# A change to a kernel

A Trainium2 kernel in raw Bass. Each change is traced through the code before it is run; then its result is given, and at the end why.

## The inputs

From the reference program:

~~~python
D_MODEL = 1024
BATCH = 1
SEQ = 1024
DEPTH = 1
HEAD_DIM = 64
N_SB_HEADS = 6
DIL_GROUPS = ((128, 1), (512, 4), (2048, 16))
HG = 2
N_DIL_HEADS = HG * len(DIL_GROUPS)
N_X_HEADS = 4
N_MEM = 256
D_FF = 2816
N_BUCKETS = 32
MAX_DISTANCE = 2048
Q_BLOCK = 128
EPS = 1e-6
N_BRANCH = 3
SB_W = N_SB_HEADS * HEAD_DIM
DIL_W = N_DIL_HEADS * HEAD_DIM
DIL_OUT_W = HG * HEAD_DIM
X_W = N_X_HEADS * HEAD_DIM
IN_COLS = 3 * SB_W + 3 * DIL_W + X_W + N_BRANCH * D_MODEL
kernel_name = "hybrid_gated_stickbreak_dilated_memory_macaron"
_drawn_inputs = setup_inputs
def setup_inputs(seed: int = 0) -> dict:
    key = jax.random.key(seed)
    ks = jax.random.split(key, 24)
    f32 = jnp.float32
    def w(k, shape, fan_in, mult=1.0):
        return jax.random.normal(k, shape, f32) * (mult * fan_in ** -0.5)
    def gain(k, shape):
        return 1.0 + 0.05 * jax.random.normal(k, shape, f32)
    return {
        "x": jax.random.normal(ks[0], (BATCH, SEQ, D_MODEL), f32),
        "mem": jax.random.normal(ks[1], (BATCH, N_MEM, D_MODEL), f32),
        "rel_bias": 0.2 * jax.random.normal(ks[2], (N_BUCKETS, N_DIL_HEADS), f32),
        "ffn1_norm": gain(ks[3], (DEPTH, D_MODEL)),
        "ffn1_w_gu": w(ks[4], (DEPTH, D_MODEL, 2 * D_FF), D_MODEL),
        "ffn1_w_down": w(ks[5], (DEPTH, D_FF, D_MODEL), D_FF),
        "mix_norm": gain(ks[6], (DEPTH, D_MODEL)),
        "mem_norm": gain(ks[7], (DEPTH, D_MODEL)),
        "w_in": w(ks[8], (DEPTH, D_MODEL, IN_COLS), D_MODEL),
        "w_mem_kv": w(ks[9], (DEPTH, D_MODEL, 2 * X_W), D_MODEL),
        "dil_q_gain": gain(ks[10], (DEPTH, HEAD_DIM)),
        "dil_k_gain": gain(ks[11], (DEPTH, HEAD_DIM)),
        "x_q_gain": gain(ks[12], (DEPTH, HEAD_DIM)),
        "x_k_gain": gain(ks[13], (DEPTH, HEAD_DIM)),
        "w_br_sb": w(ks[14], (DEPTH, SB_W, D_MODEL), SB_W),
        "w_br_dil": w(ks[15], (DEPTH, DIL_OUT_W, D_MODEL), DIL_OUT_W),
        "w_br_x": w(ks[16], (DEPTH, X_W, D_MODEL), X_W),
        "w_out": w(ks[17], (DEPTH, D_MODEL, D_MODEL), D_MODEL),
        "ffn2_norm": gain(ks[18], (DEPTH, D_MODEL)),
        "ffn2_w_gu": w(ks[19], (DEPTH, D_MODEL, 2 * D_FF), D_MODEL),
        "ffn2_w_down": w(ks[20], (DEPTH, D_FF, D_MODEL), D_FF),
    }
def setup_inputs(seed=0):
    import zlib
    import numpy as np
    out = dict(_drawn_inputs(seed))
    spreads = {}
    factors = {'rel_bias': 26.037,
     'ffn1_norm': 2.728,
     'mem_norm': 8.0,
     'dil_q_gain': 8.0,
     'dil_k_gain': 8.0,
     'x_q_gain': 8.0,
     'x_k_gain': 8.0,
     'ffn2_norm': 3.089}
    for name, (base, spread) in spreads.items():
        noise = np.random.default_rng([zlib.crc32(name.encode()), seed]).standard_normal(out[name].shape)
        drawn = base * np.exp(spread * noise) if base else spread * noise
        out[name] = jnp.asarray(drawn.astype(out[name].dtype))
    for name, factor in factors.items():
        out[name] = (out[name] * factor).astype(out[name].dtype)
    return out
~~~

## The kernel

This version passes the check below. Parts that the changes do not touch are left out, as marked.

~~~python
from contextlib import ExitStack
import numpy as np
import concourse.bass as bass
from concourse import mybir
P = 128
D = 1024
S = 1024
DT = D // P
FF = 2816
FT = FF // P
MEM = 256
MB = MEM // P
# ... lines 13 to 43 left out
    c = MERGE.index((m, b))
    return 3 if c < FILL else c % 4 if c < FILL + 2 else (c + 2) % 4
def merge_free(m, b):
    c, pair = MERGE.index((m, b)), merge_pair(m, b)
    return max((i + 1 for i in range(c) if merge_pair(*MERGE[i]) == pair), default=0)
def merge_unit(m, b):
    if b < 3:
        return U_MERGE + 3 * m + b if m < 2 else U_MERGE + 4 * m + b
    return U_MERGE + 6 + m if m < 2 else U_MERGE + 4 * m + 3
DIL = ((128, 1), (512, 4), (2048, 16))
RES, NAT = 3 * P, 2 * P
DN = 32
TOE = 1408
TOE_KINDS = ((2, 0, 8, 256, 0), (1, 0, 8, 256, 256), (1, -4, 8, 256, 512), (1, 4, 8, 256, 768), (0, 128, 1, 384, 1024))
BIAS_AT = ((0, 0, P), (1, P, P), (2, 2 * P, P), (0, 3 * P, P), (3, 4 * P, P), (1, 5 * P, P), (4, 6 * P, 2 * P))
BIAS_W = 8 * P
F32 = mybir.dt.float32
F32R = mybir.dt.float32r
ALU = mybir.AluOpType
ACT = mybir.ActivationFunctionType
AX = mybir.AxisListType
PROJ = [("norm", MEM), ("norm", MEM), ("turn", MEM), ("turn", MEM)]
PROJ += [("copy", S), ("copy", S), ("turn", S)]
PROJ += [("norm", S)] * 6 + [("turn", S)] * 2
PR_SB, PR_DIL = 4, 7
def count_before(kinds, n):
    return sum(k in kinds for k, _ in PROJ[:n])
def aux_before(n):
    return count_before(("norm", "turn"), n)
# ... lines 73 to 79 stand in the diff
def sb_step(s):
    p, i = divmod(s, PAIR_STEPS)
    c, j = (1, 7 - i) if i < 8 else (0, 11 - i)
    return p, c, j, max(j * P - 512 * c, 0)
def chain_first(s):
    return s % PAIR_STEPS in (0, 8)
def chain_last(s):
    return s % PAIR_STEPS in (7, 11)
def chains_before(s):
    return sum(chain_last(i) for i in range(s))
BESIDE = 9
assert 4 * BESIDE == SB_STEPS
def beside_unit(b):
    return U_SB + 3 + b
def beside_half(s):
    return s // 2
def half_done(s):
    return s // 2 if s % 2 and s >= 0 else None
def is_v(half):
    return half is not None and half // 2 % 3 == 2
def xq_at(s):
    return (s - 28) // 2 if s >= 28 and s % 2 == 0 else None
def is_qk(half):
    return half is not None and half < 12 and half // 2 % 3 < 2
def halves_before(half, kind):
    return sum(kind(i) for i in range(half))
def layer(nc, x, mem, weights, gains, head_gains, rel_bias, consts, onehot, out):
    ctx = ExitStack()
    with ctx:
# ... lines 109 to 214 left out
        ln_done, rstd_done, newton = sem("ln_done"), sem("rstd_done"), sem("newton")
# ... lines 216 to 219 left out
        pr_copied, pr_sq_done = sem("pr_copied"), sem("pr_sq_done")
        pr_aux, pr_ln, pr_rstd, pr_newton, pr_final = (sem(f"pr_{n}") for n in ("aux", "ln", "rstd", "newton", "final"))
# ... lines 222 to 228 left out
        xq_square, xq_sums, xq_kept, xq_ln, xq_rstd, xq_newton, xq_final = (
            sem(f"xq_{n}") for n in ("square", "sums", "kept", "ln", "rstd", "newton", "final"))
# ... lines 231 to 244 left out
        def after(eng, s, value):
            if not isinstance(value, int) or value > 0:
                eng.wait_ge(s, value)
        def at_turn(k, i, step=BODY):
            return k if i is None else step * i + k
# ... lines 250 to 257 left out
        def proj_dest(n):
# ... lines 259 to 262 left out
            if n < PR_DIL:
                return pr_x[n - PR_SB][:, :] if n < PR_SB + 2 else sb_v[0][:, :, :]
            if n < PR_DIL + 6:
                return d_qk[:, n - PR_DIL, :]
            return v_dil(n - PR_DIL - 5)[:, :, :]
        def proj_gain(n):
            return 3 if n < 2 else 2 if n < PR_DIL else 0 if n < PR_DIL + 3 else 1
# ... lines 270 to 294 left out
        def is_residue(n):
            return n >= PR_DIL and ((n - PR_DIL) % 3 > 0 or n >= PR_DIL + 6)
# ... lines 297 to 314 left out
        def _(sp):
            sp.dma_start(rel[0:32, :], rel_bias).then_inc(rel_in, 16)
            sp.dma_start(ident, consts[:, 0, :]).then_inc(ident_in, 16)
            sp.dma_start(g_raw[:], gains).then_inc(gain_in, 16)
            for k in range(DT):
                sp.dma_start(x_nat[:, k], x[:, k * P:(k + 1) * P].rearrange("(b p) c -> p b c", p=P)).then_inc(x_in[k], 16)
                if k < NRAW:
                    sp.dma_start(raw[:, k, :], weights[k]).then_inc(raw_in[k], 16)
            sp.dma_start(m_nat[:], mem.rearrange("(b p) d -> p b d", p=P)).then_inc(mem_in, 16)
            sp.dma_start(cst[:, 1:7, :], consts[:, 1:7, :]).then_inc(cst_in, 16)
            sp.dma_start(hg_raw[:], head_gains).then_inc(hgain_in, 16)
            with sp.Fori(1, UNITS // NRAW) as i:
                for r in range(NRAW):
                    sp.wait_ge(split_done, NRAW * i + r - NRAW + 1)
                    sp.dma_start(raw[:, r, :], weights[bass.ds(NRAW * i + r, 1)].rearrange("a p n -> p (a n)")
                                 ).then_inc(raw_in[r], 16)
            for m in range(DT):
                sp.wait_ge(y_ready, m + 1)
                sp.dma_start(out[:, m * P:(m + 1) * P].rearrange("(b p) c -> p b c", p=P),
                             y_nat[:, :, m * P:(m + 1) * P]).then_inc(y_out, 16)
            sp.wait_ge(y_out, 16 * DT)
        @block.gpsimd
        def _(pool):
            def square_sums(r):
                for k in range(1, DT):
                    pool.wait_ge(sq_done, DT * r + k + 1)
                    if k > 1:
                        pool.wait_ge(acc_done, (DT - 1) * r + k - 1)
                    nc.gpsimd.tensor_tensor(acc[:], acc[:], sq[:, k % 2, :], ALU.add).then_inc(acc_done, 1)
# ... lines 344 to 349 stand in the diff
                    src = bass.AP(toe_keep.tensor, hh * P * TOE + TOE_KINDS[kind][4] + P - 1, [[TOE - 1, P], [1, w]])
                    pool.dma_start(bias[:, hh, c:c + w], src).then_inc(bias_in[hh], 16)
            pool.wait_ge(d_exp, DN // 2)
            for kind in range(2):
                for hh in range(2):
                    pool.dma_start(d_st_keep[kind, hh].rearrange("(b p) -> p b", p=P), d_st[:, kind, 1, hh, :],
                                   allow_slow_non_contiguous=True).then_inc(d_st_out, 16)
            pool.wait_ge(d_st_out, 64)
            pool.dma_start(d_st0[:], d_st_keep.rearrange("k h (p c) -> p k h c", c=8)).then_inc(d_st_in, 16)
            pool.wait_ge(d_factor, 2)
            pool.dma_start(d_f_keep.rearrange("g h (p c) -> p g h c", c=8), d_f[:]).then_inc(d_f_out, 16)
            pool.wait_ge(d_f_out, 16)
            for hh in range(2):
                pool.dma_start(d_fB[hh * HD:(hh + 1) * HD, :, :],
                               d_f_keep[:, hh, :].unsqueeze(0).to_broadcast([HD, 2, S])).then_inc(d_f_in, 16)
            square_sums(2)
        @block.scalar
        def _(act):
            def split_hi(k, i=None):
                if i is None and k >= UNITS:
                    return
                act.wait_ge(raw_in[k % NRAW], 16 * (at_turn(k // NRAW, i, BODY // NRAW) + 1))
                after(act, unit_done, at_turn(k, i) - NW + 1)
                nc.scalar.activation(w_hi[:, k % NW].rearrange("p a b -> p (a b)"), raw[:, k % NRAW, :],
                                     ACT.Copy).then_inc(hi_done, 1)
            def square(r, k):
                if k > 2:
                    act.wait_ge(acc_done, 7 * r + k - 2)
                nc.scalar.activation(sq[:, k % 2, :] if k else acc[:], xT[:, k, :], ACT.Square).then_inc(sq_done, 1)
# ... lines 379 to 408 left out
            def proj_square(n):
                kind, w = PROJ[n]
                pr_sq, pr_rs, pr_vT = pr_mem if n < PR_SB else pr_x
                if kind == "norm":
                    act.wait_ge(pr_copied, n + 1)
                    after(act, pr_final, aux_before(n))
                    nc.scalar.activation(pr_sq[:, 0:w], proj_dest(n), ACT.Square).then_inc(pr_sq_done, 1)
                elif kind == "copy":
                    act.wait_ge(pr_copied, n + 1)
                    nc.scalar.activation(sb_qk[:, 0, 2 * (n - PR_SB), :], proj_dest(n), ACT.Copy).then_inc(qk_hi_done, 1)
            def proj_rstd(n):
                kind, w = PROJ[n]
                pr_sq, pr_rs, pr_vT = pr_mem if n < PR_SB else pr_x
                if kind == "norm":
                    i = count_before(("norm",), n)
                    act.wait_ge(pr_aux, aux_before(n) + 1)
# ... lines 425 to 429 left out
            def projections(n0, n1):
                for n in range(n0, n1):
                    split_hi(proj_unit(n) + AHEAD)
                    if n > n0:
                        proj_rstd(n - 1)
                    proj_square(n)
                proj_rstd(n1 - 1)
            act.preload_act_table_set("natural_log_exp_and_others")
            def memory_square(b):
                act.wait_ge(mem_in, 16)
                after(act, m_ss_done, b)
# ... lines 441 to 485 left out
            for hh in range(2):
                act.dma_start(toe_keep[hh], toe_row[hh:hh + 1, :].to_broadcast([P, TOE])).then_inc(toe_spread, 16)
# ... lines 488 to 496 left out
            def d_evacuate(n):
                w = d_width(n)
                act.wait_ge(d_turned, n + 1)
                after(act, d_pv, n - 2)
                nc.scalar.activation(d_pT[:, n % 3, 0:w], bank(2 + n % 2)[:, 0:w], ACT.Copy).then_inc(d_pT_ready, 1)
            def sb_explog(s):
                l, z = sb_l[:, s % 2, :, sb_step(s)[3]:], sb_scores_of(s)[:, :, sb_step(s)[3]:]
                act.wait_ge(sb_z, s + 1)
                after(act, sb_lo, s - 1)
# ... lines 506 to 510 left out
                after(act, sb_av, s - 2)
# ... lines 512 to 520 left out
            def xq_squares(q):
                b, cols = half_of(12 + q)
                act.wait_ge(bs_copied, 12 + q + 1)
                after(act, xq_final, q - 1)
                nc.scalar.activation(pr_x[0][:, cols], x_q[:, b - 6, cols], ACT.Square).then_inc(xq_square, 1)
            def xq_factor(q):
                cols = half_of(q)[1]
                act.wait_ge(xq_kept, q + 1)
                after(act, xq_final, q - 1)
                nc.scalar.activation(pr_x[1][:, cols], xq_kept_sums[:, q % 2, :], ACT.Ln, bias=eps_h[:, 0:1]).then_inc(xq_ln, 1)
                act.wait_ge(xq_ln, q + 1)
                nc.scalar.activation(pr_x[1][:, cols], pr_x[1][:, cols], ACT.Exp, scale=-0.5).then_inc(xq_rstd, 1)
                act.wait_ge(xq_rstd, 2 * q + 1)
                nc.scalar.activation(pr_x[0][:, cols], pr_x[1][:, cols], ACT.Square).then_inc(xq_rstd, 1)
            projections(PR_SB, PR_DIL)
            act.wait_ge(x_kept, 16)
            sb_explog(0)
            sb_explog(1)
            for s in range(SB_STEPS):
                if s:
                    sb_weights(s - 1)
                if s + 2 < SB_STEPS:
                    sb_explog(s + 2)
                if is_qk(half_done(s - 1)):
                    qk_hi(half_done(s - 1))
                if s % 4 == 0:
                    split_hi(beside_unit(s // 4) + AHEAD)
                if xq_at(s + 2) is not None and s + 2 < SB_STEPS:
                    xq_squares(xq_at(s + 2))
                if xq_at(s) is not None:
                    xq_factor(xq_at(s))
            sb_weights(SB_STEPS - 1)
            def x_exp(n):
                act.wait_ge(xa_low, n + 1)
                after(act, xa_turned, 2 * n)
                for b in range(4):
                    nc.scalar.activation(x_p[:, b, :], ps[:, 0, b * MEM:(b + 1) * MEM], ACT.Exp, bias=x_low[:, b:b + 1], scale=-1.0,
                                         accum_out=x_den[:, b:b + 1]).then_inc(xa_exp, 1)
# ... lines 559 to 564 stand in the diff
                    split_hi(proj_unit(p) + AHEAD)
                if n < 8:
                    for b in range(MB):
                        act.wait_ge(xa_turned, 2 * n + b + 1)
                        after(act, xa_pv, n)
                        nc.scalar.activation(x_pT[:, b, :], ps[:, 1, 512 * b:512 * b + 512], ACT.Copy).then_inc(xa_pT, 1)
                if n:
                    proj_rstd(p - 1)
                if n + 1 < 8:
                    x_exp(n + 1)
            for n in range(DN):
                w = d_width(n)
                act.wait_ge(d_biased, n + 1)
                nc.scalar.activation(d_p[:, n % 3, 0:w], d_p[:, n % 3, 0:w], ACT.Exp, bias=d_stat(0, n), scale=-1.0,
                                     accum_out=d_stat(1, n)).then_inc(d_exp, 1)
                if n:
                    d_evacuate(n - 1)
                if n % 8 == 0:
                    split_hi(U_MERGE + n // 8 + AHEAD)
            d_evacuate(DN - 1)
            def o_hi(i):
                nc.scalar.activation(oM_hi[:, HI_AT[i], :], o_tile(i), ACT.Copy).then_inc(o_hi_done, 1)
            def gate_sigmoid(m, b):
                act.wait_ge(mg_taken, merge_count(m, b))
                nc.scalar.activation(gate_tile(m, b), gate_tile(m, b), ACT.Sigmoid).then_inc(gate_done, 1)
            split_hi(merge_unit(1, 1) + AHEAD)
            act.wait_ge(d_gaps, 2)
            nc.scalar.activation(d_w[:].rearrange("p g h c -> p (g h c)"), d_w[:].rearrange("p g h c -> p (g h c)"),
                                 ACT.Exp).then_inc(d_weighed, 1)
            act.wait_ge(d_pv, DN)
# ... lines 595 to 637 left out
        def _(dve):
            def split_lo(k, i=None):
                if i is None and k >= UNITS:
# ... lines 641 to 650 left out
            def newton_rstd(r):
                dve.wait_ge(rstd_done, 2 * r + 2)
                nc.vector.scalar_tensor_tensor(out=sq[:, 0, :], in0=ps[:, 3, :], scalar=D * EPS, in1=sq[:, 0, :],
                                               op0=ALU.add, op1=ALU.mult).then_inc(newton, 1)
                dve.wait_ge(newton, 3 * r + 1)
                nc.vector.tensor_scalar(sq[:, 0, :], sq[:, 0, :], -0.5, 1.5, ALU.mult, ALU.add).then_inc(newton, 1)
                dve.wait_ge(newton, 3 * r + 2)
                nc.vector.tensor_tensor(rB[:], rB[:], sq[:, 0, :], ALU.mult).then_inc(newton, 1)
                dve.wait_ge(newton, 3 * r + 3)
            def ffn_gate(k, t, i=None):
                count = at_turn(t, i, 2 * GT)
                dve.wait_ge(unit_done, at_turn(k, i) + 1)
                after(dve, glu_done, count - 1)
                nc.vector.tensor_tensor(silu[:, t % 2, :], ps[:, 0, :], rB[:], ALU.mult).then_inc(gate_scaled, 1)
            def ffn_up(k, t, i=None):
                count = at_turn(t, i, 2 * GT)
                dve.wait_ge(unit_done, at_turn(k, i) + 1)
                after(dve, a_ready, count - 1)
# ... lines 669 to 716 left out
            def proj_copy(n):
                kind, w = PROJ[n]
                pr_sq, pr_rs, pr_vT = pr_mem if n < PR_SB else pr_x
                dve.wait_ge(unit_done, proj_unit(n) + 1)
                src = ps[:, proj_pair(n), 0:w]
                if kind == "turn":
                    after(dve, pr_aux, aux_before(n))
                to = pr_vT[:, 0:w] if kind == "turn" else proj_dest(n)
                if is_residue(n):
                    nc.vector.tensor_tensor(in_slots(to), by_residue(src), by_residue(rB[:]), ALU.mult).then_inc(pr_copied, 1)
                elif n < PR_SB:
                    nc.vector.tensor_copy(to, src).then_inc(pr_copied, 1)
                elif n == PR_SB:
                    nc.vector.scalar_tensor_tensor(out=to, in0=src, scalar=HD ** -0.5, in1=rB[:],
                                                   op0=ALU.mult, op1=ALU.mult).then_inc(pr_copied, 1)
                else:
                    nc.vector.tensor_tensor(to, src, rB[:], ALU.mult).then_inc(pr_copied, 1)
            def proj_final(n):
                kind, w = PROJ[n]
                pr_sq, pr_rs, pr_vT = pr_mem if n < PR_SB else pr_x
                i, a = count_before(("norm",), n), aux_before(n)
                src = ps[:, aux_pair(n), 0:w]
                if kind == "norm":
# ... lines 740 to 748 left out
                    nc.vector.tensor_tensor(proj_dest(n), proj_dest(n), pr_sq[:, 0:w], ALU.mult).then_inc(pr_final, 1)
                elif kind == "turn":
                    dve.wait_ge(pr_aux, a + 1)
                    nc.vector.tensor_copy(proj_dest(n), src.rearrange("p (b c) -> p b c", c=P)).then_inc(pr_final, 1)
                else:
                    q = 2 * (n - PR_SB)
                    dve.wait_ge(qk_hi_done, n - PR_SB + 1)
                    nc.vector.tensor_tensor(sb_qk[:, 0, q + 1, :], proj_dest(n), sb_qk[:, 0, q, :].bitcast(F32),
                                            ALU.subtract).then_inc(qk_done, 1)
            def projections(n0, n1):
                for n in range(n0, n1):
                    split_lo(proj_unit(n) + AHEAD)
                    if n > n0:
                        proj_final(n - 1)
                    proj_copy(n)
                proj_final(n1 - 1)
# ... lines 765 to 835 left out
            def sb_softplus(s):
                a = sb_step(s)[3]
                l, hi, lo = sb_l[:, s % 2, :, a:], sp_hi[:, s % 2, :, a:], sp_lo[:, s % 2, :, a:]
# ... lines 839 to 847 left out
                nc.vector.tensor_copy(hi, l).then_inc(sb_hi, 1)
                dve.wait_ge(sb_hi, s + 1)
                nc.vector.tensor_tensor(lo, l, hi.bitcast(F32), ALU.subtract).then_inc(sb_lo, 1)
# ... lines 851 to 884 left out
            def xq_keep(q):
                dve.wait_ge(xq_sums, q + 1)
                after(dve, xq_newton, 3 * q - 5)
                nc.vector.tensor_copy(xq_kept_sums[:, q % 2, :], xq_bank(q)).then_inc(xq_kept, 1)
            def xq_scale(q):
                t, cols = half_of(q)
                sq, rs = pr_x[0][:, cols], pr_x[1][:, cols]
                dve.wait_ge(xq_rstd, 2 * q + 2)
                nc.vector.scalar_tensor_tensor(out=sq, in0=xq_kept_sums[:, q % 2, :], scalar=HD * EPS, in1=sq,
                                               op0=ALU.add, op1=ALU.mult).then_inc(xq_newton, 1)
                nc.vector.scalar_tensor_tensor(out=x_q[:, t, cols], in0=x_q[:, t, cols], scalar=hg[:, 2:3], in1=rs,
                                               op0=ALU.mult, op1=ALU.mult).then_inc(xq_newton, 1)
                dve.wait_ge(xq_newton, 3 * q + 2)
                nc.vector.tensor_scalar(sq, sq, -0.5, 1.5, ALU.mult, ALU.add).then_inc(xq_newton, 1)
                dve.wait_ge(xq_newton, 3 * q + 3)
                nc.vector.tensor_tensor(x_q[:, t, cols], x_q[:, t, cols], sq, ALU.mult).then_inc(xq_final, 1)
            nc.vector.tensor_copy(tri[:], cst[:, 1:3, :]).then_inc(tri_ready, 1)
            nc.vector.tensor_copy(ident_r[:], ident).then_inc(tri_ready, 1)
            nc.vector.tensor_copy(neg_r[:], neg_mask).then_inc(tri_ready, 1)
            projections(PR_SB, PR_DIL)
            dve.wait_ge(x_kept, 16)
            sb_softplus(0)
            for s in range(SB_STEPS):
                if s:
                    sb_add(s - 1)
                if is_v(half_done(s - 1)):
                    v_out(half_done(s - 1))
                if xq_at(s) is not None:
                    xq_keep(xq_at(s))
                if s + 1 < SB_STEPS:
# ... lines 915 to 928 stand in the diff
            sb_out(SB_STEPS - 1)
            for n in range(9):
                p = PR_DIL + n
                if n:
                    proj_copy(p - 1)
                if 0 < n < 9:
                    pair, quarter = divmod(n - 1, 4)
                    dve.wait_ge(xa_pv, n)
                    nc.vector.tensor_copy(o_x[:, pair, 256 * quarter:256 * quarter + 256], bank(2)[:, 0:256]).then_inc(xa_o, 1)
                if n < 8:
# ... lines 939 to 944 stand in the diff
                    proj_final(p - 1)
            def gate_scale(m, b):
                dve.wait_ge(unit_done, merge_unit(m, b) + 1)
                if m > 1:
                    dve.wait_ge(gated_sum, 2 * m)
                nc.vector.tensor_tensor(gate_tile(m, b), ps[:, merge_pair(m, b), :], rB[:], ALU.mult).then_inc(mg_taken, 1)
            def d_take(q):
                src, to = d_group(q)
                dve.wait_ge(d_pv, 8 * q + 8)
                nc.vector.tensor_copy(to, src).then_inc(d_taken, 1)
            for n in range(DN):
                w = d_width(n)
                if n == 0:
                    dve.wait_ge(bias_in[0], 16 * len(BIAS_AT))
                    dve.wait_ge(bias_in[1], 16 * len(BIAS_AT))
                dve.wait_ge(d_z, n + 1)
                after(dve, d_turned, n - 2)
                nc.vector.tensor_tensor_reduce(d_p[:, n % 3, 0:w], ps[:, 0, n % 2 * 512:n % 2 * 512 + w], d_bias(n), 1.0, 3e38,
                                               ALU.add, ALU.min, d_stat(0, n)).then_inc(d_biased, 1)
                if n % 8 == 1:
                    if n > 8:
                        gate_scale(0, n // 8 - 1)
                    split_lo(U_MERGE + n // 8 + AHEAD)
                if n >= 10 and n % 8 == 2:
                    d_take((n - 10) // 8)
            def d_weigh():
                low12, low0 = d_st[:, 0, 0], d_st0[:, 0]
                den12, den0 = d_st[:, 1, 0], d_st0[:, 1]
                dve.wait_ge(d_st_in, 16)
# ... lines 974 to 1063 left out
        def _(pe):
            def mm(o, a, b, start, stop):
                return pe.matmul(o, a, b, start=start, stop=stop, skip_group_check=True)
            def product(pair, slot, hi, lo, width, tiles=DT, w0=0, there=None, k0=0, k1=None, read=None):
                halves = [(c, min(c + 512, width)) for c in range(0, width, 512)]
                for k in range(k0, tiles if k1 is None else k1):
# ... lines 1070 to 1072 left out
                    for c, d in halves:
                        mm(ps[:, pair, c:d], w_hi[:, slot, w0 + k, :], hi(k)[:, c:d], first, False)
                        mm(ps[:, pair, c:d], w_hi[:, slot, w0 + k, :], lo(k)[:, c:d], False, False)
                    for c, d in halves:
                        last = mm(ps[:, pair, c:d], w_lo[:, slot, w0 + k, :], hi(k)[:, c:d], False, final)
                    if read is not None and k < tiles - 1:
# ... lines 1079 to 1101 left out
            def hh(k):
                return h_hi[:, k, :]
            def hl(k):
                return h_lo[:, k, :]
            def gate_or_up(part, k, t, i=None):
                pe.wait_ge(split_done, at_turn(k, i) + 1)
                after(pe, (gate_scaled, up_scaled)[part], at_turn(t, i, 2 * GT))
                product(part, k % NW, hh, hl, S).then_inc(unit_done, 1)
            def gate_or_up_part(part, k, t, k0, k1):
                if k0 == 0:
                    pe.wait_ge(hi_done, k + 1)
                    after(pe, (gate_scaled, up_scaled)[part], t)
# ... lines 1114 to 1131 left out
            def down(g, k, slot, i=None, finish=None):
# ... lines 1133 to 1136 left out
                for m in range(DT):
                    pair = 2 + m % 2
                    if m >= 2 or i is None:
# ... lines 1140 to 1150 left out
                        last.then_inc(unit_done, GT)
                    if finish:
                        finish(m)
            def ffn(f, u0, r, finish=None):
                t0, g0, u1 = FT * f, NGRP * f, u0 + 2 * GT
                if f:
                    gate_up(u0, t0, between=lambda: norm_sum(r))
                    for q in range(1, GT):
                        gate_up(u0 + 2 * q, t0 + q)
                with pe.Fori(0, (NGRP - 1) // 2) as i:
                    for half in range(2):
                        k = u1 + 3 * GT * half
                        for q in range(GT):
                            gate_up(k + 2 * q, t0 + GT * (1 + half) + q, i)
                        down(g0 + half, k + 2 * GT, GT * half, i)
                down(g0 + NGRP - 1, u0 + FFN_UNITS - GT, 0, finish=finish)
            def norm_sum(r):
                pe.wait_ge(acc_done, 7 * r + 7)
                if r == 0:
                    pe.wait_ge(mT_done, DT)
                elif r == 1:
                    pe.wait_ge(down_added, DT * NGRP)
                else:
                    pe.wait_ge(x_added, DT)
                for c in (0, 512):
                    last = mm(ps[:, 3, c:c + 512], ones, acc[:, c:c + 512], True, True)
                last.then_inc(ss_done, 1)
            def proj(n, hi, lo, there=None, k0=0, k1=DT):
                kind, w = PROJ[n]
# ... lines 1180 to 1186 stand in the diff
                        pe.wait_ge(pr_final, aux_before(before))
                if n == PR_SB:
                    streamed(proj_pair(n), proj_unit(n) % NW, h_hi_done, h_ready, 8).then_inc(unit_done, 1)
                    return
                last = product(proj_pair(n), proj_unit(n) % NW, hi, lo, w, there=there, k0=k0, k1=k1)
                if k1 == DT:
                    last.then_inc(unit_done, 1)
            def proj_aux(n):
                kind, w = PROJ[n]
                pr_sq, pr_rs, pr_vT = pr_mem if n < PR_SB else pr_x
                i, a, to = count_before(("norm",), n), aux_before(n), aux_pair(n)
                if kind == "norm":
                    pe.wait_ge(pr_sq_done, i + 1)
                elif kind == "turn":
                    pe.wait_ge(pr_copied, n + 1)
                if kind != "copy":
                    after(pe, pr_final, a)
                if kind == "norm":
                    for c in range(0, w, 512):
                        d = min(w, c + 512)
                        last = mm(ps[:, to, c:d], head_ones, pr_sq[:, c:d], True, True)
                    last.then_inc(pr_aux, 1)
                elif kind == "turn":
# ... lines 1210 to 1223 stand in the diff
                for b in range(8):
                    last = pe.transpose(ps[:, 2 + k % 2, b * P:(b + 1) * P], x_nat[:, k, b, :], ident)
                last.then_inc(x_turned, 1)
            pe.wait_ge(ident_in, 16)
            turn_x(0)
            turn_x(1)
            for k in range(DT):
                pe.wait_ge(h_hi_done, k + 1)
                if k == 0:
                    pe.wait_ge(hi_done, 1)
                    high_high(0, 0, 0)
                    pe.wait_ge(split_done, 1)
                    rest_high(0, 0, 0)
                if k + 2 < DT:
                    turn_x(k + 2)
                elif k + 1 == DT:
                    pe.wait_ge(m_scaled, MB)
                    pe.wait_ge(xT_done, DT)
                    for c in range(DT):
                        for b in range(MB):
                            last = pe.transpose(ps[:, 2 + c // 4, (c % 4) * MEM + b * P:(c % 4) * MEM + (b + 1) * P],
                                                m_nat[:, b, c * P:(c + 1) * P], ident)
                        if c % 4 == 3:
                            last.then_inc(m_turned, 1)
                if k == 0:
                    pe.wait_ge(hi_done, 2)
                    high_high(1, 1, 0)
                    pe.wait_ge(split_done, 2)
                    rest_high(1, 1, 0)
# ... lines 1253 to 1262 left out
            def memory(n):
                proj(n, lambda k: mT_hi[:, k, :], lambda k: mT_lo[:, k, :],
                     there=(lambda k: pe.wait_ge(mT_split, k + 1)) if n == 0 else None)
            pe.wait_ge(cst_in, 16)
            norm_sum(0)
            memory(0)
            memory(1)
            pe.wait_ge(newton, 1)
            proj_aux(0)
            gate_or_up_part(0, U_FIRST[1][0], 1, 0, 4)
            proj_aux(1)
# ... lines 1274 to 1276 left out
            proj_aux(2)
            memory(3)
            gate_or_up_part(1, U_FIRST[1][1], 1, 2, 5)
            proj_aux(3)
# ... lines 1281 to 1283 left out
            pe.wait_ge(pr_final, PR_SB)
# ... lines 1285 to 1288 left out
            def sb_scores(s):
                p, c, j, a = sb_step(s)
                after(pe, sb_kept, s - 1)
# ... lines 1292 to 1302 left out
            def sb_within(s):
                a = sb_step(s)[3]
                if chain_first(s):
                    after(pe, sb_added, s)
# ... lines 1307 to 1322 left out
            def sb_values(s):
                p, c, j, a = sb_step(s)
                if chain_first(s):
                    after(pe, sb_o, chains_before(s))
# ... lines 1327 to 1332 left out
                last.then_inc(sb_av, 1)
            def beside(s, i, j):
                half = beside_half(s)
                b, cols = half_of(half)
                u, k0 = beside_unit(b), 4 * (s % 2) + i
                if k0 == 0:
                    if half % 2 == 0:
                        pe.wait_ge(split_done, u + 1)
                    after(pe, bs_copied, half)
                    if half and is_v(half - 1):
                        pe.wait_ge(bs_v, halves_before(half, is_v))
                    if xq_at(s) is not None:
                        pe.wait_ge(xq_kept, xq_at(s) + 1)
                for k in range(k0, k0 + j - i):
                    mm(beside_bank, w_hi[:, u % NW, k, :], hh(k)[:, cols], k == 0, False)
                    mm(beside_bank, w_hi[:, u % NW, k, :], hl(k)[:, cols], False, False)
                    last = mm(beside_bank, w_lo[:, u % NW, k, :], hh(k)[:, cols], False, k == DT - 1)
                if k == DT - 1:
                    last.then_inc(unit_done if half % 2 else bs_done, 1)
            def v_turn(half):
                c = half % 2
                pe.wait_ge(bs_copied, half + 1)
                for b in range(4):
                    last = pe.transpose(beside_bank[:, b * P:(b + 1) * P], pr_x[2][:, 512 * c + b * P:512 * c + (b + 1) * P], ident)
                last.then_inc(bs_turned, 1)
            def xq_sum(q):
                pe.wait_ge(xq_square, q + 1)
                if q < 3:
                    pe.wait_ge(bs_copied, 14 + q)
# ... lines 1362 to 1381 stand in the diff
                if is_v(half_done(s - 1)):
                    v_turn(half_done(s - 1))
                if xq_at(s) is not None:
                    xq_sum(xq_at(s))
                early = 0 if not s or is_v(half_done(s - 1)) or xq_at(s) is not None else 2
                if early:
                    beside(s, 0, early)
# ... lines 1389 to 1400 stand in the diff
                after(pe, xa_o, n)
                for mb in range(MB):
                    for b in range(4):
                        last = pe.transpose(ps[:, 1, mb * 512 + b * P:mb * 512 + (b + 1) * P], x_p[:, b, mb * P:(mb + 1) * P], ident)
                    last.then_inc(xa_turned, 1)
            def x_values(n):
                for mb in range(MB):
                    pe.wait_ge(xa_pT, 2 * n + mb + 1)
                    for head in range(2):
                        r, c = head * HD, n // 4 * P + head * HD
                        last = mm(bank(2)[r:r + HD, 0:256], mv[:, mb, c:c + HD], x_pT[:, mb, 256 * head:256 * head + 256],
                                  mb == 0, mb == MB - 1)
                last.then_inc(xa_pv, 1)
            def d_scores(n):
                _, i, residue = d_block(n)
                own, other = slice(i * P, (i + 1) * P), slice(i // 2 * 2 * P, (i // 2 * 2 + 2) * P)
                after(pe, d_biased, n)
                for head in range(2):
                    r = head * HD
                    if residue:
                        mm(bank(head)[:, 0:P], d_qk[r:r + HD, 2, own], d_qk[r:r + HD, 5, own], True, True)
                    else:
                        mm(bank(head)[:, 0:d_width(n)], d_qk[r:r + HD, 0, own],
                           d_qk[r:r + HD, 3, max(i - 1, 0) * P:(i + 1) * P], True, True).then_inc(d_z, 1)
                if residue:
                    for head in range(2):
                        r = head * HD
                        mm(bank(head)[:, P:RES], d_qk[r:r + HD, 1, own], d_qk[r:r + HD, 4, other], True, True).then_inc(d_z, 1)
            pe.wait_ge(sb_added, SB_STEPS)
# ... lines 1430 to 1440 stand in the diff
                    x_scores(n + 1)
                if n:
                    proj_aux(PR_DIL + n - 1)
                if n < 7:
                    proj(PR_DIL + n, hh, hl, k0=DT // 2)
                    x_values(n)
                else:
                    proj(PR_DIL + n, hh, hl, k0=DT // 2, k1=DT - 2)
                    x_values(n)
                    proj(PR_DIL + n, hh, hl, k0=DT - 2)
            pe.wait_ge(xa_o, 8)
            pe.wait_ge(pr_final, aux_before(PR_DIL + 6))
            d_scores(0)
            proj_aux(PR_DIL + 7)
            def d_turn(n):
                pe.wait_ge(d_exp, n + 1)
                after(pe, d_pT_ready, n - 1)
                for i in range(d_width(n) // P):
                    last = pe.transpose(bank(2 + n % 2)[:, i * P:(i + 1) * P], d_p[:, n % 3, i * P:(i + 1) * P], ident)
                last.then_inc(d_turned, 1)
            def d_values(n):
                _, i, residue = d_block(n)
                pe.wait_ge(d_pT_ready, n + 2)
                if n >= 16 and n % 8 == 0:
                    pe.wait_ge(d_taken, n // 8 - 1)
                held = ((2, i), (1, i // 2 * 2), (1, i // 2 * 2 + 1)) if residue else [(0, kb) for kb in range(max(i - 1, 0), i + 1)]
                for j, (g, kb) in enumerate(held):
                    for head in range(2):
                        r = head * HD
# ... lines 1470 to 1473 left out
            def gate_part(m, b, k0=0, k1=DT):
                u = merge_unit(m, b)
                if k0 == 0:
                    pe.wait_ge(split_done, u + 1)
                    after(pe, mg_taken, merge_free(m, b))
                last = product(merge_pair(m, b), u % NW, hh, hl, S, k0=k0, k1=k1)
# ... lines 1480 to 1484 left out
            pe.wait_ge(pr_final, aux_before(len(PROJ)))
# ... lines 1486 to 1498 left out
            def branches(m):
                u = merge_unit(m, 3)
                pe.wait_ge(split_done, u + 1)
                for b in BR_TURN:
                    if m == 0 and b == 1:
                        pe.wait_ge(d_taken, 4)
                    after(pe, mg_taken, merge_free(m, 3 + b))
# ... lines 1506 to 1520 left out
            for m in range(DT):
# ... lines 1522 to 1527 left out
                else:
                    last = product(2 + m % 2, u % NW, hh, hl, S, read=out_read if m == DT - 1 else None)
# ... lines 1530 to 1612 left out
~~~

## The check

Each version is built for the chip and then run in the instruction-level simulator with its race detector on. The run must end, and the outputs must be finite and agree with the reference within bounds. A version can fail by a data race, a semaphore race, a deadlock, NaN or inf, wrong values, a read of memory that it has not written, or a refusal by the build. The simulator fills memory that was never written with NaN and refuses most reads of bytes that still belong to an earlier tile.

## Change 1, to the kernel above

~~~diff
--- before.py
+++ after.py
@@ -73,7 +73,7 @@
 def proj_unit(n):
     return U_MEM[n] if n < PR_SB else U_SB + n - PR_SB if n < PR_DIL else U_DIL + 1 + n - PR_DIL
 def proj_pair(n):
-    return 2 if n < PR_SB else n % 2 if n < PR_DIL else 2 + (n - PR_DIL) % 2
+    return 2 if n < PR_SB else n - PR_SB if n < PR_SB + 2 else 3 if n < PR_DIL else 2 + (n - PR_DIL) % 2
 def aux_pair(n):
     return proj_pair(n) if n >= PR_DIL else 3 if n < PR_SB else 2
 PAIR_STEPS, SB_STEPS = 12, 36
@@ -344,6 +344,7 @@
             square_sums(0)
             square_sums(1)
             pool.wait_ge(sb_o, 6)
+            pool.wait_ge(xq_final, 4)
             pool.wait_ge(toe_spread, 32)
             for hh in range(2):
                 for kind, c, w in BIAS_AT:
@@ -559,6 +560,8 @@
             x_exp(0)
             for n in range(9):
                 p = PR_DIL + n
+                if n == 1:
+                    act.wait_ge(xq_final, 4)
                 if n:
                     proj_square(p - 1)
                 if n < 8:
@@ -915,14 +918,14 @@
                     sb_softplus(s + 1)
                 if s % 4 == 2:
                     split_lo(beside_unit(s // 4) + AHEAD)
-                if xq_at(s - 1) is not None:
-                    xq_scale(xq_at(s - 1))
                 if is_qk(half_done(s - 1)):
                     qk_lo(half_done(s - 1))
                 if s and chain_last(s - 1):
                     sb_out(s - 1)
                 if half_done(s) is not None:
                     beside_copy(half_done(s))
+                if xq_at(s - 1) in (0, 1, 2):
+                    xq_scale(xq_at(s - 1))
             sb_add(SB_STEPS - 1)
             x_lowest(0)
             v_out(2 * BESIDE - 1)
@@ -939,6 +942,8 @@
                     x_divide(n)
                 if n < 8:
                     split_lo(proj_unit(p) + AHEAD)
+                if n == 0:
+                    xq_scale(3)
                 if n + 1 < 8:
                     x_lowest(n + 1)
                 if n:
@@ -1180,7 +1185,10 @@
                 if k0 == 0:
                     pe.wait_ge(split_done, proj_unit(n) + 1)
                     if n < PR_DIL:
-                        after(pe, pr_copied, n if n < PR_SB else n - 1)
+                        if n == PR_DIL - 1:
+                            pe.wait_ge(newton, 4)
+                        else:
+                            after(pe, pr_copied, n if n < PR_SB else n - 1)
                     else:
                         before = n if n <= PR_DIL else n - 1
                         pe.wait_ge(pr_copied, before)
@@ -1210,14 +1218,6 @@
                     for b in range(w // P):
                         last = pe.transpose(ps[:, to, b * P:(b + 1) * P], pr_vT[:, b * P:(b + 1) * P], ident)
                     last.then_inc(pr_aux, 1)
-            def projections(n0, n1, hi, lo):
-                for n in range(n0, n1):
-                    proj(n, hi, lo)
-                    if n == n0:
-                        norm_sum(1)
-                    else:
-                        proj_aux(n - 1)
-                proj_aux(n1 - 1)
             def turn_x(k):
                 pe.wait_ge(x_in[k], 16)
                 after(pe, xT_done, k - 1)
@@ -1362,20 +1362,25 @@
                 else:
                     pe.wait_ge(sb_kept, SB_STEPS - 1)
                 mm(xq_bank(q), head_ones, pr_x[0][:, half_of(q)[1]], True, True).then_inc(xq_sums, 1)
-            projections(PR_SB, PR_DIL, hh, hl)
-            pe.wait_ge(pr_copied, PR_DIL)
-            pe.wait_ge(pr_final, aux_before(PR_DIL))
-            pe.wait_ge(newton, 4)
+            proj(PR_SB, hh, hl)
+            norm_sum(1)
+            proj(PR_SB + 1, hh, hl)
+            proj(PR_SB + 2, hh, hl)
             def x_scores(n):
                 pair, quarter = divmod(n, 4)
                 after(pe, xa_exp, 4 * n)
+                if n % 2 == 0:
+                    pe.wait_ge(xq_final, n // 2 + 1)
                 for b in (0, 2, 1, 3):
                     r, q0 = b // 2 * HD, (2 * quarter + b % 2) * P
                     last = mm(ps[:, 0, b * MEM:(b + 1) * MEM], x_q[r:r + HD, pair, q0:q0 + P], mkT[r:r + HD, pair, :], True, True)
                 last.then_inc(xa_z, 1)
             pe.wait_ge(tri_ready, 3)
+            pe.wait_ge(pr_copied, PR_SB + 2)
             sb_scores(0)
             sb_scores(1)
+            proj_aux(PR_SB + 2)
+            beside(0, 0, 4)
             for s in range(SB_STEPS):
                 if s + 2 < SB_STEPS:
                     sb_scores(s + 2)
@@ -1389,12 +1394,14 @@
                 if s:
                     sb_carry(s - 1)
                     sb_values(s - 1)
-                beside(s, early, 4)
-                if s + 1 == SB_STEPS:
-                    pe.wait_ge(xq_final, 1)
-                    pe.wait_ge(xq_kept, 4)
-                    x_scores(0)
+                if s:
+                    beside(s, early, 4)
+                else:
+                    pe.wait_ge(pr_final, aux_before(PR_DIL))
                 sb_within(s)
+            pe.wait_ge(xq_kept, 4)
+            x_scores(0)
+            v_turn(2 * BESIDE - 1)
             def x_turn(n):
                 pe.wait_ge(xa_prob, n + 1)
                 after(pe, xa_pT, 2 * n)
@@ -1430,11 +1437,9 @@
             for n in range(8):
                 if n == 1:
                     pe.wait_ge(sb_o, 6)
-                    pe.wait_ge(xq_final, 4)
                     pe.wait_ge(bs_v, 6)
                 proj(PR_DIL + n, hh, hl, k1=DT // 2)
                 if n == 0:
-                    v_turn(2 * BESIDE - 1)
                     sb_values(SB_STEPS - 1)
                 x_turn(n)
                 if n < 7:
~~~

### Trace

1. Hunks in diff order.
 - `proj_pair`: projection 4 stays in pair 0 and 5 in pair 1; 6 moves from pair 0 to pair 3.
 - Pool: a wait `xq_final` ≥ 4 before the `bias` DMAs.
 - ACT: at n = 1, `xq_final` ≥ 4 before `proj_square(7)`, which writes `pr_x[0]`.
 - DVE loop: `xq_scale(q)` goes to the end of the trip, only q = 0, 1, 2.
 - DVE tail: `xq_scale(3)` at n = 0, after `split_lo`.
 - PE `proj`: n = 6 waits `newton` ≥ 4 in place of `pr_copied` ≥ 5.
 - PE: `projections` is removed and its calls written out; `proj_aux(6)` and `beside(0, 0, 4)` move behind `sb_scores(0)` and `sb_scores(1)`; the waits on `pr_copied`, `pr_final` and `newton` change.
 - PE: `x_scores` gets `xq_final` waits for even n. `x_scores(0)` and `v_turn(17)` now stand after the step loop; PE's n = 1 wait on `xq_final` goes.

2. Is pair 3 free for `proj(6)`? `norm_sum(1)` writes `ps[:, 3, ...]`. `newton_rstd(0)` gives three increments, so the fourth is the first operation of `newton_rstd(1)`, whose `in0=ps[:, 3, :]` is the DVE read. That operation waits `rstd_done` ≥ 4, behind ACT's rstd operations for r = 1. So `newton` ≥ 4 means the sum has been consumed. No cycle: `norm_sum(1)` precedes `proj(6)` on PE, and DVE must finish `newton_rstd(1)` before `proj_copy(4)` can use `rB`. Closed.

3. Did dropping `projections` lose work? `PROJ[4]` and `PROJ[5]` are "copy". `proj_aux` skips its wait and both emitting branches for that kind, so the removed calls for 4 and 5 emitted nothing. `proj_aux(6)` is kept. Its `pr_copied` ≥ 7 covers DVE's read of pair 3, and `pr_final` ≥ 4 the memory projections. It raises `pr_aux` to 5, which `proj_final(6)` awaits.

4. Which PSUM do `sb_scores(0)` and `sb_scores(1)` overwrite? Their bodies are partly left out; `after(pe, sb_kept, s - 1)` shows two alternating slots, and the old code protected pairs 0 and 1 before them. The new `pr_copied` ≥ 6 covers the copies of 4 (pair 0) and 5 (pair 1). Projection 6 no longer lives there. The query and key operands are `sb_qk[:, 0, 0..3, :]`, completed by ACT's `qk_hi_done` and DVE's `qk_done`. The removed `pr_final` ≥ 5 used to stand after both. Whether `sb_scores` itself waits `qk_done` is in lines left out; `qk_done` exists for a consumer of these tiles, but the printed lines do not settle its value. This stays a residual doubt and is not a found fault.

5. Does `beside(0, 0, 4)` hit a live bank? It now runs before `pr_final` ≥ 5, while DVE may still read the transposes in pair 2. The location of `beside_bank` is inferred: at n = 1, before `proj(8)` writes pair 3, PE waits `sb_o` ≥ 6 and `bs_v` ≥ 6; before `proj(7)` writes pair 2 it waits `sb_added` ≥ 36. So the beside and output banks appear to lie in pair 3, and the `sb_within` sums in pair 2. Pair 3's old content was read by `proj_copy(6)`, which `proj_aux(6)` awaited just before. Pair 2 is guarded by `pe.wait_ge(pr_final, aux_before(PR_DIL))`, value 5, before `sb_within(0)`. `sb_values(0)`, at s = 1, reads `sb_v[0]` after that wait. The Trainium skill, page on PSUM, warns that TensorE and VectorE accessing one bank and quadrant together is an error; no such pair is left here.

6. Start-up order. PE: scores 0 and 1, `proj_aux(6)`, beside, then `sb_scores(2)`, needing `sb_kept` ≥ 1. DVE reaches `sb_softplus(0)` after `proj_final(6)`, whose `pr_aux` comes earlier on PE. ACT's `sb_explog(0)` needs only `sb_z` and `x_kept`. The beside weights are unit U_SB+3; for AHEAD of at least 1, the last projection split reaches it. At s = 0 the loop no longer calls `beside`, so tiles 0 to 3 run once; s = 1 does 4 to 7. No cycle.

7. Can ACT's explog, now earlier, clobber a projection buffer? ACT may write `sb_l` while DVE handles projection 6. The buffers DVE then uses, `pr_x[2]`, `rB` and `sb_v[0]`, stay live during the attention steps (v halves go through `pr_x[2]`, `rB` is used later), so `sb_l` cannot share them in the passing code.

8. `xq_scale` for q = 0, 1, 2. `xq_at` is 0, 1, 2, 3 at s = 28, 30, 32, 34, so scales run at s = 29, 31, 33, now after `beside_copy(14)`, `(15)`, `(16)`. ACT's `xq_squares(2)` at s = 30 waits `xq_final` ≥ 1, given at DVE s = 29. That trip's `beside_copy(14)` needs PE s = 29, which needs ACT weights no later than `sb_weights(28)`, issued at ACT s = 29. At ACT s = 32, `xq_squares(3)` waits ≥ 2, given at DVE s = 31 by the same argument. `xq_factor(3)` at s = 34 also waits ≥ 2. `xq_keep(3)` waits `xq_newton` ≥ 4, the first operation of scale 1. No deadlock or overwritten slot.

9. `xq_scale(3)` late. It needs `xq_rstd` ≥ 8, from ACT s = 34. Ahead of it on DVE are `x_lowest(0)`, `v_out(17)`, `sb_out(35)` and `x_divide(0)`. PE supplies `x_scores(0)` and `v_turn(17)` right after `sb_within(35)`, then `sb_values(35)` at n = 0. `v_turn` waits `bs_copied` ≥ 18, met at DVE s = 35. ACT runs `x_exp(0)` and its n = 0 split before its n = 1 wait. The chain advances.

10. What relied on scale 3 preceding `sb_o` 6 or `xa_low` 1? `pr_x[0]` and `pr_x[1]` are rewritten by ACT from `proj_square(7)`, now behind `xq_final` ≥ 4. `bias` is written by Pool, now behind the same wait. Could `x_exp(0)`, released by `x_lowest(0)`, write `x_p` over a buffer scale 3 uses? `x_p` is live beside `pr_x` in later projections, hence disjoint from it. The allocation of `xq_kept_sums` is left out; the Pool wait suggests an overlap with `bias`, which loads during x attention and so excludes `x_p`.

11. `x_scores` reads. n = 0, 1 take pair 0, columns 0 to 511, which is q = 0; n = 2, 3 are q = 1; n = 4, 5 q = 2; n = 6, 7 q = 3. The waits are 1, 2, 3, 4 at even n, exact, and the odd n follow on PE. `x_scores(6)` at PE n = 5 waits for 4, delivered at DVE n = 0. For `x_scores(0)`, `xq_sum(3)` waited `sb_kept` ≥ 35 and `xq_kept` ≥ 4 follows, so `ps[:, 0]` is free.

12. `v_turn(17)` earlier: `bs_copied` ≥ 18 covers `beside_bank` and its source in `pr_x[2]`; `v_out(17)` still precedes `proj(8)` through `bs_v` ≥ 6.

13. No printed line yields a failure. The riskiest new access is `proj_aux(6)` and `beside(0, 0, 4)` running beside live scores; `pr_copied` ≥ 7 inside `proj_aux` and `pr_final` ≥ 5 before `sb_within(0)` close it. The remaining risks are the unseen `qk_done` wait and a hidden alias. The forecast is a pass.

Verdict before the run: it passes the check (chance of passing: 82 in 100).

### Result

The version passed the check. It also gave the right result on a Trainium2 chip.

## Why change 1 passed

A near version failed with a data race:

~~~text
RaceCondition: Single-core race (core 0)
WRITE(bias_106) without proper synchronization with prior op READ(xq_kept_sums_118) which is DVE instruction #565, but this WRITE is only synchronized with DVE instructions through #561. The current op is SDMA packets on SWDGE queue 0 (qPoolDynamic) engines 0,1,2,3,4,5,6,7,8,9,10,11,12,13,14,15 (#9 on engine 0).
[cut]
~~~

From that version to this one:

~~~diff
--- before.py
+++ after.py
@@ -345,4 +345,5 @@
             square_sums(1)
             pool.wait_ge(sb_o, 6)
+            pool.wait_ge(xq_final, 4)
             pool.wait_ge(toe_spread, 32)
             for hh in range(2):
~~~

One place that could break was Pool's load of `bias` against the delayed `xq_scale(3)`. The near version lacked only `pool.wait_ge(xq_final, 4)`. Its message names WRITE(bias_106) against DVE's READ(xq_kept_sums_118), #565, with the write ordered only through #561. So the two buffers share bytes; their allocations are not printed.

That reader is likely `in0=xq_kept_sums[:, q % 2, :]` in `xq_scale(3)`, the scale that moved. Before the change it ran at s = 35, ahead of `sb_out(SB_STEPS - 1)`, which by the chain count likely gives the sixth `sb_o`; Pool's `pool.wait_ge(sb_o, 6)` therefore covered it. Now it follows `sb_out(SB_STEPS - 1)`, at n = 0 of the tail, so `sb_o` no longer covers it.

The added wait does. The fourth `xq_final` comes from the last operation of `xq_scale(3)`, behind `dve.wait_ge(xq_newton, 3 * q + 3)`, 12 for q = 3: all three earlier operations, the read among them, have completed. Pool issues the `bias` DMAs only after that. The rule, from the message, is that a write needs synchronization with the earlier read of the same bytes; the semaphore arithmetic comes from the code.

The trace in hindsight. The forecast was right. Step 10 decided it: it put Pool's `bias` write behind `xq_final` ≥ 4 and guessed the overlap with `xq_kept_sums` from that wait, their allocation being left out; the near version's message confirms the overlap. Step 13 ranked another access as riskiest. 

Recounted: `xq_rstd` 8 for q = 3, `xq_newton` 4 for `xq_keep(3)`, `pr_final` 5 before `sb_within(0)`.

Steps 4, 5, 7 and 11 rested on left-out lines: the `qk_done` wait, the place of `beside_bank`, the place of `sb_l`, and the mapping of `half_of`. The pass shows no fault from these in the simulator; it does not print the lines. The separate chip run gave the right result.

To carry over. When a reader is moved behind the operation whose semaphore released a later DMA into bytes it shares, check that the DMA's issuer now also waits on a semaphore raised after that read completes.
